# A change to a kernel

A Trainium2 kernel in Tile for eight cores. Each change is traced through the code before it is run; then its result is given, and at the end why.

## The inputs

From the reference program:

~~~python
D_MODEL = 1024
BATCH = 1
SEQ = 1024
DEPTH = 2
GRID_W = 64
CTX_LEN = 256
N_MIXERS = 2
D_FF = 4 * D_MODEL
N_MOD = 6
NORM_EPS = 1e-6
MLA_HEADS = 8
MLA_NOPE = 128
MLA_ROPE = 64
MLA_V = 128
MLA_Q_RANK = 384
MLA_KV_RANK = 256
ROPE_BASE = 10000.0
Q_BLOCK = 128
GLA_HEADS = 4
GLA_DK = D_MODEL // 2 // GLA_HEADS
GLA_DV = D_MODEL // GLA_HEADS
GLA_GATE_RANK = 16
GLA_TAU = 16.0
GLA_CHUNK = 64
kernel_name = 'hybrid_mla_gla_diffusion_trunk'
_drawn_inputs = setup_float32
def setup_float32(seed: int = 0) -> dict:
    key = jax.random.key(0)
    ks = jax.random.split(key, 32)
    D = D_MODEL
    n_a = (DEPTH + N_MIXERS - 1) // N_MIXERS
    n_b = DEPTH // N_MIXERS
    def nrm(k, shape, scale):
        return jax.random.normal(k, shape, jnp.float32) * scale
    return {
        'x': nrm(ks[0], (BATCH, SEQ, D), 1.0),
        'c': nrm(ks[1], (BATCH, D), 1.0),
        'ctx': nrm(ks[2], (BATCH, CTX_LEN, D), 1.0),
        'c_ctx': nrm(ks[3], (D,), 1.0),
        'ada_w': nrm(ks[4], (DEPTH, D, N_MOD * D), 0.5 * D ** -0.5),
        'ada_b': nrm(ks[5], (DEPTH, N_MOD * D), 0.02),
        'norm_g': 1.0 + nrm(ks[6], (DEPTH, 4, D), 0.02),
        'mlp_w1': nrm(ks[7], (DEPTH, D, D_FF), D ** -0.5),
        'mlp_w2': nrm(ks[8], (DEPTH, D_FF, D), D_FF ** -0.5),
        'mla_w_dq': nrm(ks[9], (n_a, D, MLA_Q_RANK), D ** -0.5),
        'mla_g_q': 1.0 + nrm(ks[10], (n_a, MLA_Q_RANK), 0.02),
        'mla_w_uq': nrm(ks[11], (n_a, MLA_Q_RANK, MLA_HEADS * (MLA_NOPE + MLA_ROPE)), MLA_Q_RANK ** -0.5),
        'mla_w_dkv': nrm(ks[12], (n_a, D, MLA_KV_RANK + MLA_ROPE), D ** -0.5),
        'mla_g_kv': 1.0 + nrm(ks[13], (n_a, MLA_KV_RANK), 0.02),
        'mla_w_ukv': nrm(ks[14], (n_a, MLA_KV_RANK, MLA_HEADS * (MLA_NOPE + MLA_V)), MLA_KV_RANK ** -0.5),
        'mla_w_o': nrm(ks[15], (n_a, MLA_HEADS * MLA_V, D), (MLA_HEADS * MLA_V) ** -0.5),
        'gla_w_q': nrm(ks[16], (n_b, D, GLA_HEADS * GLA_DK), D ** -0.5),
        'gla_w_k': nrm(ks[17], (n_b, D, GLA_HEADS * GLA_DK), D ** -0.5),
        'gla_w_v': nrm(ks[18], (n_b, D, GLA_HEADS * GLA_DV), D ** -0.5),
        'gla_w_r': nrm(ks[19], (n_b, D, GLA_HEADS * GLA_DV), D ** -0.5),
        'gla_w_gate1': nrm(ks[20], (n_b, 2, D, GLA_GATE_RANK), D ** -0.5),
        'gla_w_gate2': nrm(ks[21], (n_b, 2, GLA_GATE_RANK, GLA_HEADS * GLA_DK), GLA_GATE_RANK ** -0.5),
        'gla_b_gate': nrm(ks[22], (n_b, 2, GLA_HEADS * GLA_DK), 0.1),
        'gla_g_o': 1.0 + nrm(ks[23], (n_b, GLA_DV), 0.02),
        'gla_w_o': nrm(ks[24], (n_b, GLA_HEADS * GLA_DV, D), (GLA_HEADS * GLA_DV) ** -0.5),
    }
def setup_float32(seed=0):
    import zlib
    import numpy as np
    out = dict(_drawn_inputs(seed))
    spreads = {}
    factors = {'norm_g': 2.887, 'mla_g_q': 8.0, 'mla_g_kv': 6.382, 'gla_b_gate': 3.213, 'gla_g_o': 8.0}
    for name, (base, spread) in spreads.items():
        noise = np.random.default_rng([zlib.crc32(name.encode()), seed]).standard_normal(out[name].shape)
        drawn = base * np.exp(spread * noise) if base else spread * noise
        out[name] = jnp.asarray(drawn.astype(out[name].dtype))
    for name, factor in factors.items():
        out[name] = (out[name] * factor).astype(out[name].dtype)
    return out
def setup_inputs():
    return {k: jnp.asarray(v).astype(jnp.bfloat16) for k, v in setup_float32(0).items()}
~~~

## The kernel

This version passes the check below. Parts that the changes do not touch are left out, as marked.

~~~python
import contextlib
import numpy as np
import ml_dtypes
import concourse.bass as bass
from concourse import mybir
from concourse.libnrt import PhysicalAddress, get_dma_mask_from_physical, logical_to_physical_core_id
A8 = ("core_a", "core_b", "hbm")
bf = mybir.dt.bfloat16
f32 = mybir.dt.float32
u16 = mybir.dt.uint16
f16 = mybir.dt.float16
AF = mybir.ActivationFunctionType
Op = mybir.AluOpType
AX = mybir.AxisListType
GROUPS = [list(range(8))]
EPS = 1e-6
SC = (128 + 64) ** -0.5
def input_shard_spec():
    return {
        "x": (None, A8, None),
        "ctx": (None, A8, None),
        "ada_w": (None, None, A8),
        "ada_b": (None, A8),
        "mlp_w1": (None, None, A8),
        "mlp_w2": (None, A8, None),
        "mla_w_uq": (None, None, A8),
        "mla_w_ukv": (None, None, A8),
    }
def _consts():
    ident = np.eye(128, dtype=np.float32)
    ones = np.ones((128, 128), np.float32)
# ... lines 32 to 52 left out
def kernel(tc, ins, outs):
    nc = tc.nc
    V, A, G, T, SP = nc.vector, nc.scalar, nc.gpsimd, nc.tensor, nc.sync
# ... lines 56 to 60 left out
    SYNC = mybir.DependencyInfo(mybir.DependencyClass.Sync, mybir.DependencyReason.DATA)
    pid = SP.partition_id()
    def load(dst, src, after=None):
        i = SP.dma_start(out=dst, in_=src)
        if after is not None:
            tc.add_manual_dep(i.ins, after.ins.name, SYNC, reason="load order")
        return i
    def xchg(o, i, pat, kind):
        with tc.collective(replica_groups=GROUPS, shared_outs=[o], sems=1) as cc:
            (r,) = cc.sems
            inc = cc.remote_dma_broadcast_einops(o, i, remote_sem=r, **{kind: pat})
            cc.wait_inc(r, inc, acquire=[o])
    def mm(o, pairs):
        n = len(pairs)
        for idx, (l, r) in enumerate(pairs):
            last = T.matmul(o, lhsT=l, rhs=r, start=(idx == 0), stop=(idx == n - 1))
        return last
    with tc.sbuf_pool(name="wts", bufs=1) as W, tc.sbuf_pool(name="act", bufs=1) as P:
        ca = P.tile([128, 640], bf, name="ca")
        mpool = tc.sbuf_pool(name="mla", bufs=1, reuse_waits="tile")
        MP = mpool.__enter__()
        xl = MP.tile([128, 1024], bf, name="xl")
        xc = MP.tile([32, 1024], bf, name="xc")
        vecs = MP.tile([128, 128], bf, name="vecs")
        V.memset(vecs[:], 0.0)
        vc0 = MP.tile([16, 128], bf, name="vc0")
# ... lines 87 to 90 left out
        A.dma_start(out=vc0[8:16, :], in_=ins["c_ctx"][:].rearrange("(k p) -> k p", p=128))
        A.dma_start(out=vecs[16:80, :], in_=ins["norm_g"][:, :, :].rearrange("d n (k p) -> (d n k) p", p=128))
        A.dma_start(out=vecs[80:92, :], in_=ins["ada_b"][:, :].rearrange("d (k p) -> (d k) p", p=128))
        A.dma_start(out=vecs[92:95, :], in_=ins["mla_g_q"][0].rearrange("(k p) -> k p", p=128))
        A.dma_start(out=vecs[95:97, :], in_=ins["mla_g_kv"][0].rearrange("(k p) -> k p", p=128))
        A.dma_start(out=vecs[97:99, :], in_=ins["gla_g_o"][0].rearrange("(k p) -> k p", p=128))
        A.preload_act_table_set("natural_log_exp_and_others")
        ada = [W.tile([128, 8, 1024], bf, name="ada0", tag="w16", bufs=4)]
        def load_ada(t, d, after=None):
            src = ins["ada_w"][d].rearrange("(k p) c -> p k c", p=128)
            for q in range(4):
                load(t[:, 2 * q:2 * q + 2, 0:768], src[:, 2 * q:2 * q + 2, :], after)
        load_ada(ada[0], 0)
        wdkv = W.tile([128, 8, 512], bf, name="wdkv", tag="w8a", bufs=2)
        wdq = W.tile([128, 8, 512], bf, name="wdq", tag="w8a", bufs=2)
        load(wdkv[:, :, 0:320], ins["mla_w_dkv"][0].rearrange("(k p) c -> p k c", p=128))
        csk = P.tile([128, 160], f16, name="csk")
        load(csk[:, 0:128], cs_d[:, bass.ds(pid * 128, 128)])
        load(csk[:, 128:160], cs_d[:, 1024:1056])
        wukv = W.tile([128, 2, 256], bf, name="wukv")
        wuq = W.tile([128, 3, 256], bf, name="wuq")
        idf = P.tile([128, 128], f32, name="idf")
        idh = P.tile([128, 128], f16, name="idh")
        mgb = P.tile([128, 1024], f16, name="mgb")
        ident, ones, dup = ca[:, 0:128], ca[:, 128:256], ca[:, 256:384]
        eps = P.tile([128, 1], f32, name="eps")
        V.memset(eps[:], EPS)
        epsd = P.tile([128, 1], f32, name="epsd")
        V.memset(epsd[:], EPS / 256.0)
        oms = []
        for e_ in (18, 9, 10):
            om = P.tile([128, 128], bf, name=f"om{e_}")
            V.memset(om[:], 2.0 ** -e_)
            oms.append(om)
        one = P.tile([128, 1], f32, name="one")
        V.memset(one[:], 1.0)
        c80 = P.tile([128, 1], f32, name="c80")
        V.memset(c80[:], 80.0)
        def swap_cols(t_, base, kk):
            for b in range(4):
                G.tensor_copy(out=t_[:, 0:kk, base + 64 + 16 * b: base + 80 + 16 * b],
                              in_=t_[:, 0:kk, base + 16 * (b ^ 1): base + 16 * (b ^ 1) + 16])
        swap_cols(wdkv, 256, 8)
        V.tensor_copy(out=idf[:], in_=ident)
        V.tensor_copy(out=idh[:], in_=ident)
        xT = P.tile([128, 8, 160], f32, name="xT")
        vT = P.tile([128, 128], f32, name="vT")
        scT = P.tile([128, 8, 2], bf, name="scT")
        hT = P.tile([128, 8, 160], f16, name="hT")
        sq = P.tile([128, 8, 160], bf, name="sq")
        yq = P.tile([128, 8, 160], bf, name="yq")
        xy = P.tile([128, 8, 160], bf, name="xy")
        xS = P.tile([128, 8, 160], f16, name="xS")
        Sxx = P.tile([128, 160], f32, name="Sxx")
        tmp = P.tile([128, 8, 160], f16, name="tmp", tag="yg", bufs=2)
        mods = [None, None]
        def ada_mm(d, adat, psp):
            ps = psp.tile([128, 512], f32, name="b")
            for k in range(8):
                for j in range(6):
                    T.matmul(ps[:, 2 * j:2 * j + 2], lhsT=adat[:, k, j * 128:(j + 1) * 128], rhs=scT[:, k, :],
                             start=(k == 0 and j == 0), stop=(k == 7), skip_group_check=True)
            return ps
        def ada_loc(d, ps):
            mloc = P.tile([128, 6, 2], f32, name=f"mloc{d}")
            ml_i = V.tensor_tensor(out=mloc[:], in0=ps[:, 0:12].rearrange("p (j v) -> p j v", v=2),
                            in1=vT[:, 80 + 6 * d:86 + 6 * d].unsqueeze(2).to_broadcast([128, 6, 2]), op=Op.add)
            return mloc, ml_i
        def make_mod(d, mloc):
            M = P.tile([128, 8, 12], f32, name=f"M{d}")
# ... lines 161 to 163 left out
            def g(n):
                o = 16 + d * 32 + n * 8
                return vT[:, o:o + 8].unsqueeze(2).to_broadcast([128, 8, 2])
            for nm, sl, n, add in (("s1", 1, 0, 1.0), ("g1", 2, 1, 0.0), ("s2", 4, 2, 1.0), ("g2", 5, 3, 0.0)):
                t_ = P.tile([128, 8, 2], f32, name=f"{nm}_{d}")
# ... lines 169 to 174 left out
        def rstd_from(psp, sqs, n, inv, dt=f32, div=1.0, fill=None, keep=None):
            ps = psp.tile([128, 512], f32, name="b")
# ... lines 177 to 180 left out
            r = MP.tile([128, 160], f32, name="rstd", bufs=2)
# ... lines 182 to 187 left out
            rh = P.tile([128, 160], f16, name="rstdh", bufs=2)
            A.activation(out=rh[:, 0:n], in_=r[:, 0:n], func=AF.Exp, scale=-0.5)
            return rh
        def spread(src, n, mul=1.0):
            t_ = P.tile([128, 8, 160], f16, name="spread", bufs=3)
            G.tensor_scalar(out=t_[:, :, 0:128], in0=src[:, :, 0:1].to_broadcast([128, 8, 128]), scalar1=mul, scalar2=1.0,
                            op0=Op.mult, op1=Op.mult)
            if n > 128:
                G.tensor_scalar(out=t_[:, :, 128:160], in0=src[:, :, 1:2].to_broadcast([128, 8, 32]), scalar1=mul, scalar2=1.0,
                                op0=Op.mult, op1=Op.mult)
            return t_
        def post_part(ys, GB, SB, yg, ygs, n):
            for c0, nch, y in ys:
                c1 = c0 + nch
                A.activation(out=sq[:, c0:c1, 0:n], in_=y, func=AF.Square)
                V.tensor_tensor(out=yg[:, c0:c1, 0:n], in0=y, in1=GB[:, c0:c1, 0:n], op=Op.mult)
                if c1 == 8:
                    V.tensor_tensor(out=yq[:, c0:c1, 0:n], in0=yg[:, c0:c1, 0:n], in1=yg[:, c0:c1, 0:n], op=Op.mult)
                (V if c0 else G).tensor_tensor(out=xy[:, c0:c1, 0:n], in0=yg[:, c0:c1, 0:n], in1=xT[:, c0:c1, 0:n], op=Op.mult)
                if c1 < 8:
                    A.activation(out=yq[:, c0:c1, 0:n], in_=yg[:, c0:c1, 0:n], func=AF.Square)
                G.tensor_tensor(out=ygs[:, c0:c1, 0:n], in0=yg[:, c0:c1, 0:n], in1=SB[:, c0:c1, 0:n], op=Op.mult)
        last_h, last_e = [], []
        def resid(bank, wbank, groups, yg, ygs, BB, n, nw, mid=None):
            def wm(rhs, k):
                o = wbank()
                w = rhs.shape[1] * (rhs.shape[2] if len(rhs.shape) > 2 else 1)
                for _ in range(k):
                    T.matmul(o[:, 0:w], lhsT=ident, rhs=rhs, start=True, stop=True)
# ... lines 217 to 230 left out
            rh = P.tile([128, 160], f16, name="rstdh", bufs=2)
            r2 = P.tile([128, 160], f16, name="rstdh", bufs=2)
            t_ = P.tile([128, 160], f32, name="ssum", bufs=1)[:, 0:n]
# ... lines 234 to 236 left out
            def bc(v, a, b):
                return v[:, 0:n].unsqueeze(1).to_broadcast([128, b - a, n])
            def by_r(a, b):
                return V.tensor_tensor(out=ygs[:, a:b, 0:n], in0=ygs[:, a:b, 0:n], in1=bc(rh, a, b), op=Op.mult)
            def add_x(a, b):
                return V.tensor_tensor(out=ygs[:, a:b, 0:n], in0=ygs[:, a:b, 0:n], in1=xS[:, a:b, 0:n], op=Op.add)
            def by_r2(a):
                return V.tensor_tensor(out=ygs[:, a:a + 2, 0:n], in0=ygs[:, a:a + 2, 0:n], in1=bc(r2, a, a + 2), op=Op.mult)
            def to_h(a):
                i = V.tensor_tensor(out=hT[:, a:a + 2, 0:n], in0=ygs[:, a:a + 2, 0:n], in1=BB[:, a:a + 2, 0:n], op=Op.add)
                if nw or a < 4:
                    wm(hT[:, a:a + 2, 0:n], 3)
                return i
            tp = [t_, pst[2][:, 0:n], pst[1][:, 0:n], Sxx[:, 0:n], rh[:, 0:n]]
            def tt(o, a, b, op):
                return V.tensor_tensor(out=o, in0=a, in1=b, op=op)
            def norm2():
                i = V.tensor_scalar(out=t_, in0=t_, scalar1=EPS, scalar2=None, op0=Op.max)
                A.activation(out=t_, in_=t_, func=AF.Ln)
                last_e.append(A.activation(out=r2[:, 0:n], in_=t_, func=AF.Exp, scale=-0.5))
                wm(r2[:, 0:n], 4)
                return i
# ... lines 259 to 268 left out
            if nw:
                wm(hT[:, 6:8, 0:n], nw)
            def add_xT(k, after=lh, square=True):
                a = 4 * (k % 2)
                b = a + 4
                with tc.issue_after(after.ins):
                    if k < 2:
                        return V.tensor_tensor(out=yg[:, a:b, 0:n], in0=yg[:, a:b, 0:n], in1=bc(rh, a, b), op=Op.mult)
                    i = V.tensor_tensor(out=xT[:, a:b, 0:n], in0=xT[:, a:b, 0:n], in1=yg[:, a:b, 0:n], op=Op.add)
                if square:
                    A.activation(out=sq[:, a:b, 0:n], in_=xT[:, a:b, 0:n], func=AF.Square)
                return i
            return add_xT
        def sum_xx(pb, n):
            mm(pb[:, 0:n], [(ones, sq[:, c, 0:n]) for c in range(8)])
            A.activation(out=Sxx[:, 0:n], in_=pb[:, 0:n], func=AF.Identity, scale=1 / 1024, bias=eps[:, 0:1])
        def warm(psp, rhs, n, name="b", bufs=None):
            ps = psp.tile([128, 512], f32, name=name) if bufs is None else psp.tile([128, 512], f32, name=name, bufs=bufs)
            w = 1
            for d_ in rhs.shape[1:]:
                w *= d_
            for _ in range(n):
                T.matmul(ps[:, 0:w], lhsT=ident, rhs=rhs, start=True, stop=True)
        BANKS = [(0, 3), (3, 3), (6, 2)]
        wo = W.tile([128, 8, 1024], bf, name="wo", tag="w16", bufs=4)
        ada1 = W.tile([128, 8, 1024], bf, name="ada1", tag="w16", bufs=4)
        wm0 = W.tile([128, 8192], bf, name="wm0", tag="w16", bufs=4)
        w1 = wm0[:, 0:4096].rearrange("p (k c) -> p k c", k=8)
        w2 = wm0[:, 4096:8192].rearrange("p (k c) -> p k c", k=4)
        orv = P.tile([128, 8, 160], bf, name="orv")
        if True:
            csq = MP.tile([128, 1280], f16, name="csq")
            qT = MP.tile([128, 1280], f16, name="qT")
            qrT = MP.tile([128, 1280], f16, name="qrT")
            KT = MP.tile([128, 1280], f16, name="KT")
            Vt = MP.tile([128, 10, 128], bf, name="Vt")
            ckr = MP.tile([128, 8, 3, 160], f16, name="ckr")
            cqr = MP.tile([128, 8, 3, 160], f16, name="cqr")
            ckT = MP.tile([128, 3, 160], f16, name="ckT")
            cqT = MP.tile([128, 3, 160], f16, name="cqT")
            with tc.psum_pool(name="psA", bufs=8, reuse_waits="tile") as ps:
                pv = ps.tile([128, 1024], bf, name="b")
                T.transpose(pv[:, 0:16], vc0[:], ident[0:16, 0:16])
                cT = P.tile([128, 16], f32, name="cT")
                V.tensor_copy(out=cT[:], in_=pv[:, 0:16])
                sg = MP.tile([128, 16], f32, name="sg")
# ... lines 315 to 320 left out
                pxl = ps.tile([128, 1024], bf, name="b")
                pxc = ps.tile([128, 1024], bf, name="b")
# ... lines 323 to 330 left out
                pv = ps.tile([128, 1024], bf, name="b")
# ... lines 332 to 356 left out
                pk = ps.tile([128, 512], f32, name="b")
                for m in range(3):
                    mm(pk[:, m * 160:(m + 1) * 160], [(wdkv[:, k, m * 128:(m + 1) * 128], hT[:, k, :]) for k in range(8)])
                sqk = MP.tile([128, 3, 160], bf, name="sqk", bufs=2)
                A.activation(out=sqk[:, 0:2, :], in_=pk[:, 0:320].rearrange("p (m t) -> p m t", m=2), func=AF.Square)
                krs = MP.tile([128, 160], f16, name="krs")
                V.tensor_tensor(out=krs[:], in0=pk[:, 320:480], in1=csk[:], op=Op.mult)
                rk = rstd_from(ps, [sqk[:, 0, :], sqk[:, 1, :]], 160, 1.0 / 256)
                pkr = ps.tile([128, 512], f32, name="b")
# ... lines 366 to 371 left out
                pq = ps.tile([128, 512], f32, name="b")
                for m in range(3):
                    mm(pq[:, m * 160:(m + 1) * 160], [(wdq[:, k, m * 128:(m + 1) * 128], hT[:, k, :]) for k in range(8)])
                sqq = MP.tile([128, 3, 160], bf, name="sqk", bufs=2)
# ... lines 376 to 382 left out
                BLK = [(0, lambda t_, k: t_[:, 0:4, k, 0:128], 512), (512, lambda t_, k: t_[:, 4:8, k, 0:128], 512),
                       (1024, lambda t_, k: t_[:, 0:8, k, 128:160], 256)]
                for o0, f, n in BLK:
                    pb = ps.tile([128, 512], f32, name="b")
                    mm(pb[:, 0:n], [(wukv[:, k, 0:128], f(ckr, k)) for k in range(2)])
                    A.copy(out=KT[:, o0:o0 + n], in_=pb[:, 0:n])
                ckc = MP.tile([128, 2, 256], f16, name="ckc")
# ... lines 390 to 394 left out
                for j0, j1 in ((0, 4), (4, 8), (8, 10)):
                    pb = ps.tile([128, 512], f32, name="b")
# ... lines 397 to 400 left out
                for o0, f, n in BLK:
                    pb = ps.tile([128, 512], f32, name="b")
                    mm(pb[:, 0:n], [(wuq[:, k, 0:128], f(cqr, k)) for k in range(3)])
                    A.mul(out=qT[:, o0:o0 + n], in_=pb[:, 0:n], mul=SC)
                    pb = ps.tile([128, 512], f32, name="b")
# ... lines 406 to 411 left out
            def load_mlp(d, w1t, w2t, after):
                s1 = ins["mlp_w1"][d].rearrange("(k p) c -> p k c", p=128)
                s2 = ins["mlp_w2"][d].rearrange("(k p) c -> p k c", p=128)
                for q in range(2):
                    load(w1t[:, 4 * q:4 * q + 4, :], s1[:, 4 * q:4 * q + 4, :], after)
                for q in range(2):
                    load(w2t[:, 2 * q:2 * q + 2, :], s2[:, 2 * q:2 * q + 2, :], after)
            load_mlp(0, w1, w2, lastV)
            load_ada(ada1, 1, lastV)
            wk = W.tile([128, 8, 512], bf, name="wk", tag="w8a", bufs=2)
            wq = W.tile([128, 8, 512], bf, name="wq", tag="w8a", bufs=2)
            wv = W.tile([128, 8, 1024], bf, name="wv", tag="w16", bufs=4)
            wr = W.tile([128, 8, 1024], bf, name="wr", tag="w16", bufs=4)
            wgo = W.tile([128, 8, 1024], bf, name="wgo", tag="w16", bufs=4)
            wg1 = W.tile([128, 8, 48], bf, name="wg1")
            cg = W.tile([128, 775], f16, name="cg")
            load(cg[:], cg_d[:, :], lastV)
            wg2 = W.tile([64, 2, 512], bf, name="wg2")
            def load_nm(t_, nm, nq, after):
                src = ins[nm][0].rearrange("(k p) c -> p k c", p=128)
                s = 8 // nq
                for q in range(nq):
                    load(t_[:, s * q:s * q + s, :], src[:, s * q:s * q + s, :], after)
# ... lines 435 to 437 left out
            oT = MP.tile([128, 8, 160], bf, name="oT")
            with tc.psum_pool(name="psB", bufs=1, reuse_waits="tile") as ps:
                st_ = {}
                def scores(i):
                    lat = i < 8
                    qs = slice(i * 128, (i + 1) * 128)
                    S = ps.tile([128, 1536], f32, name="S", bufs=2)
# ... lines 445 to 451 left out
                    mx = MP.tile([128, 1], f32, name="mx", bufs=3)
                    V.tensor_reduce(out=mx[:], in_=S[:, 0:nk], axis=AX.X, op=Op.max, negate=True)
                    p = MP.tile([128, 1280], bf, name="p", bufs=3)
                    rs = MP.tile([128, 1], f32, name="rs", bufs=4)
# ... lines 456 to 458 left out
                def transposes(i):
                    p, rs, nj = st_[i]
                    pT = MP.tile([128, 1280], bf, name="pT", bufs=2)
                    for h0 in range(0, nj, 5):
                        h1 = min(nj, h0 + 5)
                        pp = ps.tile([128, 1024], bf, name="pt", bufs=2)
                        for j in range(h0, h1):
                            T.transpose(pp[:, (j - h0) * 128:(j - h0 + 1) * 128], p[:, j * 128:(j + 1) * 128], ident)
                        eng = V.tensor_copy if h0 == 0 else A.copy
                        eng(out=pT[:, h0 * 128:h1 * 128], in_=pp[:, 0:(h1 - h0) * 128])
                    return pT
                def pv_mul(i, pT, po):
                    p, rs, nj = st_[i]
                    ri = MP.tile([128, 1], f32, name="ri", bufs=3)
                    V.reciprocal(out=ri[:], in_=rs[:])
                    mm(po, [(pT[:, j * 128:(j + 1) * 128], Vt[:, (j if nj > 2 else 8 + j), :]) for j in range(nj)])
                    on = MP.tile([128, 128], bf, name="on", bufs=5)
                    A.activation(out=on[:], in_=po, func=AF.Copy, scale=ri[:, 0:1])
                    return on
                def out_t(idx, ons):
                    pot = ps.tile([128, 1024], bf, name="pt", bufs=2)
                    for j, on in enumerate(ons):
                        T.transpose(pot[:, j * 128:(j + 1) * 128], on[:], ident)
                    n = len(ons)
                    pv_ = pot[:, 0:n * 128]
                    if idx[0] >= 8:
                        V.tensor_copy(out=oT[:, :, 128:160], in_=pv_.rearrange("p (r t) -> p r t", r=8))
                    else:
                        V.tensor_copy(out=oT[:, idx[0]:idx[0] + n, 0:128], in_=pv_.rearrange("p (i t) -> p i t", i=n))
# ... lines 488 to 506 left out
        def mlp_f(BP, d, n, w1t):
            hgt = BP.tile([128, 10240], f16, name="hg", tag="big", bufs=2)
            hg = hgt[:, 0:64 * n].rearrange("p (q r c t) -> p q r c t", q=4, r=8, c=2)
            fT = BP.tile([128, 4, 8, 160], bf, name="fT")
            with tc.collective(replica_groups=GROUPS, shared_outs=[hg[:, q] for q in range(4)], sems=4) as cc:
                incs = [cc.remote_dma_broadcast_einops(hg[:, q], hT[:, 2 * q:2 * q + 2, 0:n], remote_sem=cc.sems[q],
                                                       repeat="R p c t -> S p R c t") for q in range(4)]
                with tc.psum_pool(name=f"psM{d}", bufs=8, reuse_waits="tile") as ps:
                    pf = [[ps.tile([128, 512], f32, name="b") for m in range(4)] for b in range(2)]
# ... lines 516 to 523 left out
                    def act2(o, p, i):
                        w = p.shape[1]
                        rl = BP.tile([128, 512], bf, name="rl", bufs=4)
                        if i % 4 < 3:
                            A.activation(out=rl[:, 0:w], in_=p, func=AF.Relu)
                        else:
                            V.tensor_scalar(out=rl[:, 0:w], in0=p, scalar1=0.0, scalar2=None, op0=Op.max)
                        rv = rl[:, 0:w].rearrange("p (r t) -> p r t", r=o.shape[1])
                        V.tensor_tensor(out=o, in0=rv, in1=rv, op=Op.mult)
# ... lines 533 to 535 left out
                    if n > 128:
                        for m in range(4):
                            pc = ps.tile([128, 512], f32, name="b")
# ... lines 539 to 542 left out
        def mlp_y0(BP, fT, w2t, post, tail):
            yp = BP.tile([128, 10240], bf, name="yp", tag="big", bufs=2)
            yr = BP.tile([128, 10240], bf, name="yr", tag="big", bufs=2)
            def view(t_, c0, nch):
                return t_[:, c0 * 1280:(c0 + nch) * 1280].rearrange("p (s c t) -> p s c t", s=8, c=nch)
            with tc.collective(replica_groups=GROUPS, shared_outs=[view(yr, *g) for g in BANKS], sems=3) as cc, \
                    tc.psum_pool(name="psY0", bufs=8, reuse_waits="tile") as ps:
                incs = []
                for gi, (c0, nch) in enumerate(BANKS):
                    yv = view(yp, c0, nch)
                    for c in range(nch):
                        for r0, nr, t0, t1 in ((0, 4, 0, 128), (4, 4, 0, 128), (0, 8, 128, 160)):
                            py = ps.tile([128, 512], f32, name="b")
# ... lines 556 to 563 left out
                with tc.issue_after(lasty.ins):
                    sum_xx(ps.tile([128, 512], f32, name="b"), 160)
                for gi, (c0, nch) in enumerate(BANKS):
                    yv = view(yr, c0, nch)
                    cc.wait_inc(cc.sems[gi], incs[gi], acquire=[yv])
                    pb = ps.tile([128, 512], f32, name="b")
                    mm(pb[:, 0:nch * 160], [(ident, yv[:, r, :, :]) for r in range(8)])
                    post(ps, c0, nch, pb[:, 0:nch * 160].rearrange("p (c t) -> p c t", t=160))
                return tail(lambda: ps.tile([128, 512], f32, name="b"))
        YB = [(0, 512), (512, 256), (768, 256)]
        def mlp_y1(BP, fT, w2t, post):
            yp = BP.tile([128, 10240], bf, name="yp", tag="big", bufs=2)
            yr = BP.tile([128, 10240], bf, name="yr", tag="big", bufs=2)
            def view(t_, c0, n):
                return t_[:, c0 * 8:(c0 + n) * 8].rearrange("p (s c) -> p s c", s=8)
            with tc.collective(replica_groups=GROUPS, shared_outs=[view(yr, *g) for g in YB], sems=3) as cc, \
                    tc.psum_pool(name="psY1", bufs=8, reuse_waits="tile") as ps:
                incs = []
                for gi, (c0, n) in enumerate(YB):
                    yv = view(yp, c0, n)
                    step = 512 // n
                    for s in range(0, 8, step):
                        py = ps.tile([128, 512], f32, name="b")
# ... lines 587 to 593 left out
                    if gi == 1:
                        yv = view(yr, *YB[0])
                        cc.wait_inc(cc.sems[0], incs[0], acquire=[yv])
                        yh = BP.tile([128, 4, 512], bf, name="yh")
                        pre = G.tensor_tensor(out=yh[:], in0=yv[:, 0:4, :], in1=yv[:, 4:8, :], op=Op.add)
                for gi, (c0, n) in enumerate(YB):
# ... lines 600 to 605 left out
                    pb = ps.tile([128, 512], f32, name="b")
                    mm(pb[:, 0:n], [(ident, yv[:, r, :]) for r in range(nr)])
                    post(ps, gi, c0, n, pb[:, 0:n])
        with tc.psum_pool(name="psC", bufs=8, reuse_waits="tile") as ps:
            yg = P.tile([128, 8, 160], f16, name="yg", tag="yg", bufs=2)
            ygs = P.tile([128, 8, 160], f16, name="ygs", tag="yg", bufs=2)
            for c0, nch in BANKS:
                pb = ps.tile([128, 512], f32, name="b")
# ... lines 614 to 618 left out
            b_ = lambda: ps.tile([128, 512], f32, name="b")
# ... lines 620 to 625 left out
        BP = bpool.__enter__()
# ... lines 627 to 632 left out
        dgs = BP.tile([128, 8, 128], f16, name="dgs")
# ... lines 634 to 643 left out
        yg = P.tile([128, 8, 160], f16, name="yg", tag="yg", bufs=2)
        ygs = P.tile([128, 8, 160], f16, name="ygs", tag="yg", bufs=2)
        def to_gla(b_):
            pbs = [b_(), b_()]
            def gain_rows():
                for hh in range(2):
                    mm(pbs[hh][:], [(ones, dgs[:, 4 * hh:4 * hh + 4, :])])
            f = resid(b_, b_, BANKS, yg, ygs, BB1, 160, 0, gain_rows)
            with tc.issue_after(last_e[-1].ins):
                for hh in range(2):
                    A.copy(out=mgb[:, hh * 512:(hh + 1) * 512], in_=pbs[hh][:])
            return f
        add_xT = mlp_y0(BP, fT, w2, lambda ps, c0, nch, pb: post_part([(c0, nch, pb)], GB2, SB1, yg, ygs, 160),
                        to_gla)
        wm1 = W.tile([128, 8192], bf, name="wm1", tag="w16", bufs=4)
# ... lines 659 to 663 left out
        with tc.sbuf_pool(name="gla", bufs=1, reuse_waits="tile") as Q:
            hg33 = Q.tile([64, 160], bf, name="hg33")
            V.memset(hg33[:], 1.0)
            aT = Q.tile([128, 8, 128], bf, name="aT")
            G.memset(aT[:], 0.0)
            ktok = Q.tile([128, 640], bf, name="ktok")
            vl = Q.tile([128, 1024], bf, name="vl")
            vc = Q.tile([128, 256], bf, name="vc")
            qd = Q.tile([128, 512], bf, name="qd")
            kd = Q.tile([128, 512], bf, name="kd")
            Es = Q.tile([128, 2, 16], f32, name="Es")
            qt = Q.tile([128, 8, 128], bf, name="qt")
            kt = Q.tile([128, 8, 128], bf, name="kt")
            Us = [Q.tile([128, 8, 130 + 2 * l], f32, name=f"Us{l}") for l in range(2)]
            Ur = [Q.tile([128, 8, 130 + 2 * l], f32, name=f"Ur{l}") for l in range(2)]
            ss = Q.tile([128, 8, 256], bf, name="ss")
            sr = Q.tile([128, 8, 256], bf, name="sr")
            rc = Q.tile([128, 1024], f32, name="rc")
            xtm = W.tile([128, 8, 512], bf, name="xtm", tag="w8a", bufs=2)[:].rearrange("p k c -> p (k c)")
            xtm, ygr, rtok = xtm[:, 0:2048].bitcast(f32), xtm[:, 2048:3072].bitcast(f16), xtm[:, 3072:3074].bitcast(f32)
            rsil = Q.tile([128, 1024], bf, name="rsil")
            with tc.psum_pool(name="psE", bufs=1, reuse_waits="tile") as ps:
                def bank():
                    return ps.tile([128, 512], f32, name="b", bufs=4)
                def wide():
                    return ps.tile([128, 1024], f32, name="z", bufs=2)
                hl, hc = (lambda k: hT[:, k, 0:128]), (lambda k: hT[:, k, 128:160])
                ph = bank()
                lph = mm(ph[0:48, 0:160], [(wg1[:, k, :], hT[:, k, :]) for k in range(8)])
# ... lines 693 to 701 left out
                for d in range(2):
# ... lines 703 to 707 left out
                    za = Q.tile([128, 640], f32, name="za", bufs=2)
# ... lines 709 to 713 left out
                for z, za in zs:
                    zm = Q.tile([128, 640], f16, name="zm", bufs=2)
                    with tc.issue_after(lxa.ins):
                        lxa = V.tensor_scalar(out=zm[:], in0=z[:, 0:640], scalar1=80.0, scalar2=0.0, op0=Op.add, op1=Op.min)
                    A.activation(out=za[:], in_=za[:], func=AF.Ln, bias=one[:, 0:1])
                    with tc.issue_after(lxa.ins):
                        lxa = V.tensor_tensor(out=zm[:], in0=zm[:], in1=za[:], op=Op.subtract)
                    g.append(zm)
                with tc.issue_after(zlast.ins):
                    pb = bank()
                    lk = mm(pb[:], [(hl(k), wk[:, k, :]) for k in range(8)])
                    A.copy(out=ktok[:, 0:512], in_=pb[:])
                def v_lat(hh):
                    pb = bank()
                    i = mm(pb[:], [(hl(k), wv[:, k, hh * 512:(hh + 1) * 512]) for k in range(8)])
                    V.tensor_copy(out=vl[:, hh * 512:(hh + 1) * 512], in_=pb[:])
                    return i
                with tc.issue_after(lk.ins):
                    lk = v_lat(0)
                psc = bank()
                ke = []
                for d in range(2):
                  with tc.issue_after(lk.ins):
                    z = wide()
                    mm(z[:, 0:512], [(cg[:, 256 * d:256 * d + 128], g[d][:, 0:512])])
                    lk = mm(z[:, 512:640], [(cg[:, 256 * d + 128:256 * d + 256], g[d][:, 512:640])])
                    E = Q.tile([128, 640], bf, name="E", bufs=2)
                    A.activation(out=E[:], in_=z[:, 0:640], func=AF.Exp, scale=1 / 16)
                    k_ = Q.tile([128, 640], bf, name=f"ke{d}")
                    lke = V.tensor_tensor(out=k_[:], in0=ktok[:], in1=E[:], op=Op.mult)
                    ke.append(k_)
                with tc.issue_after(lk.ins):
                    pb = bank()
                    for h in range(4):
                        lvc = mm(pb[32 * h:32 * h + 32, 0:256], [(hc(k), wv[:, k, h * 256:(h + 1) * 256]) for k in range(8)])
                    A.copy(out=vc[:], in_=pb[:, 0:256])
                for d in range(2):
                    for h in range(4):
                        mm(psc[:, 16 * d + 3 * h:16 * d + 3 * h + 3], [(g[d][:, h * 128:(h + 1) * 128], cg[:, 768:771])])
                    lastd = mm(psc[:, 16 * d + 12:16 * d + 16], [(g[d][:, 512:640], cg[:, 771:775])])
                A.activation(out=Es[:].rearrange("p d e -> p (d e)"), in_=psc[:, 0:32], func=AF.Exp, scale=1 / 16)
                EsL = Es[:, :, 0:12].rearrange("p d (h e) -> p h d e", e=3)
                EsC = Es[:, :, 12:16].rearrange("p d h -> p h d")
# ... lines 757 to 761 left out
                for l in range(2):
                    UV = Us[l][:, :, 0:128].bitcast(bf).rearrange("p (h v) (d c) -> p h d v c", v=2, d=2)
                    for h in range(4):
                        pb = bank()
                        for d in range(2):
                            if l == 0:
                                lu = mm(pb[:, 256 * d:256 * d + 256], [(ke[d][32 * h:32 * h + 32, 512:640], vc[32 * h:32 * h + 32, :])])
                            else:
                                mm(pb[:, 256 * d:256 * d + 256], [(ke[d][:, h * 128:(h + 1) * 128], vl[:, h * 256:(h + 1) * 256])])
                        o_, i_ = UV[:, h], pb[:].rearrange("p (d v c) -> p d v c", d=2, v=2)
                        if l or h % 2:
                            A.copy(out=o_, in_=i_)
                        else:
                            luv = V.tensor_copy(out=o_, in_=i_)
                    if l == 0:
                        with tc.issue_after(lu.ins):
                            v_lat(1)
                add_xT(3, add_xT(2, luv, False), False)
                with tc.collective(replica_groups=GROUPS, shared_outs=[Ur[0][:], Ur[1][:]], sems=2) as cc:
                    incs = [cc.remote_dma_broadcast_einops(Ur[l][:], Us[l][:], remote_sem=cc.sems[l], rearrange="R p S f -> S p R f")
                            for l in range(2)]
                    with tc.issue_after(cc.triggers[-1].ins):
                        G.tensor_tensor(out=xS[:, :, 0:128], in0=xT[:, :, 0:128], in1=SB3[:, :, 0:128], op=Op.mult)
                    Eb = {}
                    for d in range(2):
                        pb = bank()
                        for h in range(4):
                            mm(pb[:, h * 128:(h + 1) * 128], [(g[d][:, h * 128:(h + 1) * 128], cg[:, 512 + 128 * d:640 + 128 * d])])
                        for sg_ in (1.0, -1.0):
                            e_ = Q.tile([128, 512], bf, name="Eb", bufs=4)
                            A.activation(out=e_[:], in_=pb[:], func=AF.Exp, scale=sg_ / 16)
                            Eb[d, sg_] = e_
                    pr = wide()
                    def r_mm(hh):
                        for e in range(4 * hh, 4 * hh + 4):
                            mm(pr[:, e * 128:(e + 1) * 128], [(wr[:, k, e * 128:(e + 1) * 128], hl(k)) for k in range(8)])
                    def sig(hh):
                        x_ = rc[:, hh * 512:(hh + 1) * 512]
                        A.activation(out=x_, in_=pr[:, hh * 512:(hh + 1) * 512], func=AF.Relu, bias=c80[:, 0:1])
                        A.activation(out=x_, in_=x_, func=AF.Exp, scale=-1.0, bias=c80[:, 0:1])
                        A.activation(out=x_, in_=x_, func=AF.Ln, bias=one[:, 0:1])
                        A.activation(out=x_, in_=x_, func=AF.Exp, scale=-1.0)
# ... lines 804 to 812 left out
                    for l in range(2):
                        cc.wait_inc(cc.sems[l], incs[l], acquire=[Ur[l][:]])
                        UV = Ur[l][:, :, 0:128].bitcast(bf).rearrange("p r (d c) -> p r d c", d=2)
                        for i in range(8):
                            for d in range(2):
                                r = i if d == 0 else 7 - i
                                if l == 1:
                                    sd, sc_ = ss[:, r, d * 128:(d + 1) * 128], Ur[1][:, r, 130 + d:131 + d]
                                    if d == 0:
                                        with tc.issue_after(lss.ins):
                                            lss = A.activation(out=sd, in_=st[d], func=AF.Copy, scale=sc_)
                                    else:
# ... lines 825 to 831 left out
                                sn = Q.tile([128, 128], f32, name=f"st{d}", bufs=8)
                                lst = V.scalar_tensor_tensor(out=sn[:], in0=st[d], scalar=Ur[l][:, r, 128 + d:129 + d],
                                                       in1=UV[:, r, d, :], op0=Op.mult, op1=Op.add)
                                st[d] = sn[:]
                with tc.issue_after(lsg.ins):
                    G.tensor_tensor(out=sq[:, :, 0:128], in0=xT[:, :, 0:128], in1=xT[:, :, 0:128], op=Op.mult)
                with tc.issue_after(lss.ins):
                    A.copy(out=kd[:], in_=pkd[:])
                    sig(1)
                with tc.issue_after(lst.ins):
                    for t_, src, s_ in ((qt, qd, 1.0), (kt, kd, -1.0)):
                        for d in range(2):
                            V.tensor_tensor(out=t_[:, 4 * d:4 * d + 4, :].rearrange("p h t -> p (h t)"), in0=src[:],
                                            in1=Eb[d, s_ if d == 0 else -s_][:], op=Op.mult)
                    for d in range(2):
                        pa = bank()
                        for h in range(4):
                            mm(pa[:, h * 128:(h + 1) * 128], [(kt[:, 4 * d + h, :], qt[:, 4 * d + h, :])])
                        V.copy_predicated(out=aT[:, 4 * d:4 * d + 4, :],
                                          mask=ca[:, 384 + 128 * d:512 + 128 * d].bitcast(u16).unsqueeze(1).to_broadcast([128, 4, 128]),
                                          data=pa[:].rearrange("p (h t) -> p h t", h=4))
                    prv = pr[:].rearrange("p (h v t) -> p v h t", v=2, t=128)
                    for v in range(2):
                        for hh in range(2):
                            V.scalar_tensor_tensor(out=rsil[:].rearrange("p (h v t) -> p v h t", v=2, t=128)[:, v, 2 * hh:2 * hh + 2], in0=prv[:, v, 2 * hh:2 * hh + 2], scalar=vT[:, 97 + v:98 + v],
                                                   in1=rc[:].rearrange("p (h v t) -> p v h t", v=2, t=128)[:, v, 2 * hh:2 * hh + 2], op0=Op.mult, op1=Op.mult)
                po = wide()
                def out_mm(e, l, r, first=False):
                    T.matmul(po[:, e * 128:(e + 1) * 128], lhsT=l, rhs=r, start=first, stop=False, skip_group_check=True)
                for e in range(8):
                    h, vh = e // 2, e % 2
                    lv = vl[:, h * 256 + vh * 128:h * 256 + (vh + 1) * 128]
                    out_mm(e, lv, aT[:, h, :], e % 4 == 0)
                    out_mm(e, lv, aT[:, 4 + h, :])
                late = [bank() for _ in range(3)]
                mm(late[0][:, 0:128], [(ones, sq[:, c, 0:128]) for c in range(8)])
                for hh in range(2):
                    for m in range(4):
                        T.transpose(late[1 + hh][:, m * 128:(m + 1) * 128], xT[:, hh * 4 + m, 0:128], idf[:])
                xchg(sr[:], ss[:], "R p S f -> S p R f", "rearrange")
                sqo = Q.tile([128, 8, 128], bf, name="sqo")
                yv = Q.tile([128, 1024], bf, name="yv")
                ygl = Q.tile([128, 8, 128], bf, name="ygl")
                pn = bank()
                rn = Q.tile([128, 512], f32, name="rn")
                rnh = Q.tile([128, 512], bf, name="rnh")
                for e in range(8):
                    out_mm(e, sr[:, e, 0:128], qt[:, e // 2, :])
                    out_mm(e, sr[:, e, 128:256], qt[:, 4 + e // 2, :])
                for hh in range(2):
                    sl, s2_ = slice(hh * 512, hh * 512 + 512), slice(hh * 256, hh * 256 + 256)
                    A.activation(out=sqo[:, hh * 4:hh * 4 + 4, :].rearrange("p e t -> p (e t)"), in_=po[:, sl], func=AF.Square)
                    V.tensor_tensor(out=yv[:, sl], in0=po[:, sl], in1=rsil[:, sl], op=Op.mult)
                    for h in range(2 * hh, 2 * hh + 2):
                        mm(pn[:, h * 128:(h + 1) * 128], [(ones, sqo[:, 2 * h, :]), (ones, sqo[:, 2 * h + 1, :])])
                wz = wide()
                for k_ in range(4):
                    T.matmul(wz[:, 0:512], lhsT=ident, rhs=sqo[:, 4:8, :], start=True, stop=True)
                for hh in range(2):
# ... lines 891 to 893 left out
                    V.tensor_tensor(out=ygl[:, hh * 4:hh * 4 + 4, :].rearrange("p (h v) t -> p h v t", v=2),
                                    in0=yv[:, hh * 512:hh * 512 + 512].rearrange("p (h v t) -> p h v t", v=2, t=128),
                                    in1=rnh[:, s2_].rearrange("p (h t) -> p h t", h=2).unsqueeze(2).to_broadcast([128, 2, 2, 128]),
                                    op=Op.mult)
                with tc.issue_after(lrn.ins):
                    A.activation(out=Sxx[:, 0:128], in_=late[0][:, 0:128], func=AF.Identity, scale=1 / 1024, bias=eps[:, 0:1])
                    for hh in range(2):
                        A.copy(out=xtm[:, hh * 512:(hh + 1) * 512], in_=late[1 + hh][:])
                yg = P.tile([128, 8, 160], f16, name="yg", tag="yg", bufs=2)
                ygs = P.tile([128, 8, 160], f16, name="ygs", tag="yg", bufs=2)
                for hh in range(2):
                    pb = bank()
                    for m in range(4):
                        c = hh * 4 + m
# ... lines 908 to 910 left out
                def yg_rows():
                    pt_ = ps.tile([128, 1024], f16, name="b", bufs=4)
                    for c in range(8):
                        T.transpose(pt_[:, c * 128:(c + 1) * 128], yg[:, c, 0:128], idh[:])
                    ptok = bank()
                    mm(ptok[:, 0:1], [(sq[:, c, 0:128], oms[0][:, 0:1]) for c in range(8)])
                    rows.extend((pt_, ptok))
# ... lines 918 to 927 left out
        BP = bpool.__enter__()
        of = BP.tile([128, 1024], bf, name="of")
        ygt = BP.tile([128, 1024], f32, name="ygt")
        fT, _ = mlp_f(BP, 1, 128, w1b)
        s2 = BP.tile([128, 4], f32, name="s2")
        def fin(ps, gi, c0, n, pb):
            sc = BP.tile([128, 512], bf, name="sc", bufs=2)
            A.activation(out=sc[:, 0:n], in_=pb, func=AF.Square, accum_out=s2[:, gi:gi + 1])
            V.tensor_tensor(out=ygt[:, c0:c0 + n], in0=pb, in1=mgb[:, c0:c0 + n], op=Op.mult)
            if gi == 1:
                V.tensor_tensor(out=s2[:, 3:4], in0=s2[:, 0:1], in1=s2[:, 1:2], op=Op.add)
                V.tensor_scalar(out=s2[:, 3:4], in0=s2[:, 3:4], scalar1=1 / 1024, scalar2=EPS, op0=Op.mult, op1=Op.add)
        mlp_y1(BP, fT, w2b, fin)
        rt = BP.tile([128, 1], f32, name="rt")
        A.activation(out=rt[:], in_=s2[:, 2:3], func=AF.Ln, scale=1 / 1024, bias=s2[:, 3:4])
        A.activation(out=rt[:], in_=rt[:], func=AF.Exp, scale=-0.5)
        ogt = BP.tile([128, 10240], bf, name="og", tag="big", bufs=2)
        og = ogt[:, 0:8192].rearrange("p (q a c) -> p q a c", q=4, a=8)
        outr = out[0].rearrange("(r p) (q f) -> p q r f", p=128, q=4)
        PC = [(0, 128, 0), (0, 128, 1), (0, 128, 2), (0, 64, 3), (64, 128, 3)]
# ... lines 948 to 970 left out
~~~

## The check

Each version is built for the chip and then run in the instruction-level simulator with its race detector on. The run must end, and the outputs must be finite and agree with the reference within bounds. A version can fail by a data race, a semaphore race, a deadlock, NaN or inf, wrong values, a read of memory that it has not written, or a refusal by the build. The simulator fills memory that was never written with NaN and refuses most reads of bytes that still belong to an earlier tile. Tile gives a tile its slot at its first write; tiles of one tag take their slots in the order in which the code first writes them, while other ready work may be reordered; a deadlock over slots is found when the kernel is built.

## Change 1, to the kernel above

~~~diff
--- before.py
+++ after.py
@@ -670,7 +670,6 @@
             vl = Q.tile([128, 1024], bf, name="vl")
             vc = Q.tile([128, 256], bf, name="vc")
             qd = Q.tile([128, 512], bf, name="qd")
-            kd = Q.tile([128, 512], bf, name="kd")
             Es = Q.tile([128, 2, 16], f32, name="Es")
             qt = Q.tile([128, 8, 128], bf, name="qt")
             kt = Q.tile([128, 8, 128], bf, name="kt")
@@ -729,28 +728,28 @@
                     V.tensor_copy(out=vl[:, hh * 512:(hh + 1) * 512], in_=pb[:])
                     return i
                 with tc.issue_after(lk.ins):
-                    lk = v_lat(0)
-                psc = bank()
+                    pb = bank()
+                    for h in range(4):
+                        lk = mm(pb[32 * h:32 * h + 32, 0:256], [(hc(k), wv[:, k, h * 256:(h + 1) * 256]) for k in range(8)])
+                    A.copy(out=vc[:], in_=pb[:, 0:256])
+                psc, pv0 = bank(), bank()
                 ke = []
                 for d in range(2):
-                  with tc.issue_after(lk.ins):
-                    z = wide()
-                    mm(z[:, 0:512], [(cg[:, 256 * d:256 * d + 128], g[d][:, 0:512])])
-                    lk = mm(z[:, 512:640], [(cg[:, 256 * d + 128:256 * d + 256], g[d][:, 512:640])])
+                    with tc.issue_after(lk.ins):
+                        z = wide()
+                        mm(z[:, 0:512], [(cg[:, 256 * d:256 * d + 128], g[d][:, 0:512])])
+                        mm(z[:, 512:640], [(cg[:, 256 * d + 128:256 * d + 256], g[d][:, 512:640])])
+                        for h in range(4):
+                            mm(psc[:, 16 * d + 3 * h:16 * d + 3 * h + 3], [(g[d][:, h * 128:(h + 1) * 128], cg[:, 768:771])])
+                        lk = mm(psc[:, 16 * d + 12:16 * d + 16], [(g[d][:, 512:640], cg[:, 771:775])])
                     E = Q.tile([128, 640], bf, name="E", bufs=2)
                     A.activation(out=E[:], in_=z[:, 0:640], func=AF.Exp, scale=1 / 16)
                     k_ = Q.tile([128, 640], bf, name=f"ke{d}")
                     lke = V.tensor_tensor(out=k_[:], in0=ktok[:], in1=E[:], op=Op.mult)
                     ke.append(k_)
-                with tc.issue_after(lk.ins):
-                    pb = bank()
-                    for h in range(4):
-                        lvc = mm(pb[32 * h:32 * h + 32, 0:256], [(hc(k), wv[:, k, h * 256:(h + 1) * 256]) for k in range(8)])
-                    A.copy(out=vc[:], in_=pb[:, 0:256])
-                for d in range(2):
-                    for h in range(4):
-                        mm(psc[:, 16 * d + 3 * h:16 * d + 3 * h + 3], [(g[d][:, h * 128:(h + 1) * 128], cg[:, 768:771])])
-                    lastd = mm(psc[:, 16 * d + 12:16 * d + 16], [(g[d][:, 512:640], cg[:, 771:775])])
+                    with tc.issue_after(lk.ins):
+                        for k in range(4 * d, 4 * d + 4):
+                            lk = T.matmul(pv0[:], lhsT=hl(k), rhs=wv[:, k, 0:512], start=(k == 0), stop=(k == 7))
                 A.activation(out=Es[:].rearrange("p d e -> p (d e)"), in_=psc[:, 0:32], func=AF.Exp, scale=1 / 16)
                 EsL = Es[:, :, 0:12].rearrange("p d (h e) -> p h d e", e=3)
                 EsC = Es[:, :, 12:16].rearrange("p d h -> p h d")
@@ -774,6 +773,8 @@
                         else:
                             luv = V.tensor_copy(out=o_, in_=i_)
                     if l == 0:
+                        with tc.issue_after(luv.ins):
+                            V.tensor_copy(out=vl[:, 0:512], in_=pv0[:])
                         with tc.issue_after(lu.ins):
                             v_lat(1)
                 add_xT(3, add_xT(2, luv, False), False)
@@ -836,10 +837,9 @@
                 with tc.issue_after(lsg.ins):
                     G.tensor_tensor(out=sq[:, :, 0:128], in0=xT[:, :, 0:128], in1=xT[:, :, 0:128], op=Op.mult)
                 with tc.issue_after(lss.ins):
-                    A.copy(out=kd[:], in_=pkd[:])
                     sig(1)
                 with tc.issue_after(lst.ins):
-                    for t_, src, s_ in ((qt, qd, 1.0), (kt, kd, -1.0)):
+                    for t_, src, s_ in ((qt, qd, 1.0), (kt, pkd, -1.0)):
                         for d in range(2):
                             V.tensor_tensor(out=t_[:, 4 * d:4 * d + 4, :].rearrange("p h t -> p (h t)"), in0=src[:],
                                             in1=Eb[d, s_ if d == 0 else -s_][:], op=Op.mult)
@@ -858,16 +858,6 @@
                 po = wide()
                 def out_mm(e, l, r, first=False):
                     T.matmul(po[:, e * 128:(e + 1) * 128], lhsT=l, rhs=r, start=first, stop=False, skip_group_check=True)
-                for e in range(8):
-                    h, vh = e // 2, e % 2
-                    lv = vl[:, h * 256 + vh * 128:h * 256 + (vh + 1) * 128]
-                    out_mm(e, lv, aT[:, h, :], e % 4 == 0)
-                    out_mm(e, lv, aT[:, 4 + h, :])
-                late = [bank() for _ in range(3)]
-                mm(late[0][:, 0:128], [(ones, sq[:, c, 0:128]) for c in range(8)])
-                for hh in range(2):
-                    for m in range(4):
-                        T.transpose(late[1 + hh][:, m * 128:(m + 1) * 128], xT[:, hh * 4 + m, 0:128], idf[:])
                 xchg(sr[:], ss[:], "R p S f -> S p R f", "rearrange")
                 sqo = Q.tile([128, 8, 128], bf, name="sqo")
                 yv = Q.tile([128, 1024], bf, name="yv")
@@ -876,17 +866,24 @@
                 rn = Q.tile([128, 512], f32, name="rn")
                 rnh = Q.tile([128, 512], bf, name="rnh")
                 for e in range(8):
-                    out_mm(e, sr[:, e, 0:128], qt[:, e // 2, :])
+                    out_mm(e, sr[:, e, 0:128], qt[:, e // 2, :], e % 4 == 0)
                     out_mm(e, sr[:, e, 128:256], qt[:, 4 + e // 2, :])
+                for e in range(8):
+                    h, vh = e // 2, e % 2
+                    lv = vl[:, h * 256 + vh * 128:h * 256 + (vh + 1) * 128]
+                    out_mm(e, lv, aT[:, h, :])
+                    out_mm(e, lv, aT[:, 4 + h, :])
                 for hh in range(2):
                     sl, s2_ = slice(hh * 512, hh * 512 + 512), slice(hh * 256, hh * 256 + 256)
                     A.activation(out=sqo[:, hh * 4:hh * 4 + 4, :].rearrange("p e t -> p (e t)"), in_=po[:, sl], func=AF.Square)
                     V.tensor_tensor(out=yv[:, sl], in0=po[:, sl], in1=rsil[:, sl], op=Op.mult)
                     for h in range(2 * hh, 2 * hh + 2):
                         mm(pn[:, h * 128:(h + 1) * 128], [(ones, sqo[:, 2 * h, :]), (ones, sqo[:, 2 * h + 1, :])])
-                wz = wide()
-                for k_ in range(4):
-                    T.matmul(wz[:, 0:512], lhsT=ident, rhs=sqo[:, 4:8, :], start=True, stop=True)
+                late = [bank() for _ in range(3)]
+                mm(late[0][:, 0:128], [(ones, sq[:, c, 0:128]) for c in range(8)])
+                for hh in range(2):
+                    for m in range(4):
+                        T.transpose(late[1 + hh][:, m * 128:(m + 1) * 128], xT[:, hh * 4 + m, 0:128], idf[:])
                 for hh in range(2):
                     s2_ = slice(hh * 256, hh * 256 + 256)
                     A.activation(out=rn[:, s2_], in_=pn[:, s2_], func=AF.Ln, scale=1 / 256, bias=eps[:, 0:1])
~~~

### Trace

1. The diff, in order.
   - Q pool: the SBUF tile `kd` is dropped.
   - Gate section, tag "b" (4 banks): the `vc` product moves ahead of the E loop. `psc` and the new `pv0` are held together. The psc matmuls move into the d loop, and `pv0` takes k 0-3 at d=0 and k 4-7 at d=1. `v_lat(0)`, `lvc` and `lastd` go.
   - l==0 branch: `vl[:, 0:512]` is copied from `pv0` on VectorE.
   - `kt`: `src` becomes the PSUM tile `pkd`, and the copy into `kd` goes.
   - `po` (tag "z", two banks): the `sr` products come first with the start flag, the `vl`/`aT` products second.
   - `late` (three banks) moves after the `pn` loop, and `wz` goes.

2. Hidden names. `lvc`, `lastd` and `kd` have no reader in the printed lines after the change. Lines 757 to 761 and 804 to 812 are left out, so a use there cannot be excluded; a stale name would stop the build. The printed lines show `A.copy(out=kd[:], in_=pkd[:])` as the fill of `kd`, and that line is removed along with its only printed reader. Nothing printed supports a fault here, but some uncertainty remains.

3. `vc` moved early. The output is `pb[32 * h:32 * h + 32, 0:256]`, with `hc(k)` of 32 columns as the stationary operand and eight k steps. For h=0 the partitions are 0-31, for h=1 32-63, for h=3 96-127. Does the start at h=1 clear h=0's sums? The Trainium skill's PSUM page limits a first_mm clear to the quadrants written, and each h owns one quadrant. The operands `hT` and `wv` are the ones `v_lat(0)` would have read at this place. `A.copy(out=vc[:], ...)` reads all 128 partitions after all four h, and `vc` is first read in the l==0 loop. Each byte has its writer.

4. The d loop.
   - d=0: z gets columns 0-511 (bank 0) and 512-639 (bank 1); psc gets columns 0,3,6,9 with width 3, then 12-15. Then pv0 takes k=0 (start), 1, 2, 3.
   - d=1: psc columns 16-27 and 28-31; pv0 k=4 to 7, with stop at k=7.
   - Every psc item is one complete matmul, so a later start in the same bank clears only bits and leaves the finished data. `Es` reads 0:32, and all 32 columns are written.
   - Can a psc start clear the partial sum in pv0 between k=3 and k=4? `pv0` is a separate 512-fp32 tile and so a separate bank, and z is in tag "z". No clear reaches it.
   - pv0 multiplies `hl(k)` by `wv[:, k, 0:512]`, exactly v_lat(0)'s product, 128 by 512.

5. Queue order versus data. Each `issue_after(lk.ins)` binds the earlier TensorE instruction before `lk` is reassigned inside the block. The TensorE chain is: ktok product, vc, z/psc d=0, pv0 k0-3, z/psc d=1, pv0 k4-7. It needs `g[0]` and `g[1]`, which come from VectorE and ScalarE work on earlier z tiles. Do those wait on a later TensorE instruction? In the printed lines the zm work follows only `lxa`, `z` and `za`, all upstream. The two z slots come free when zm has read them. No cycle.

6. Tag "b" slots over this stretch. First writes: ktok pb, vc pb, psc, pv0, then the four l=0 banks, the v_lat(1) bank, and four l=1 banks. With psc and pv0 held, two slots remain for the ktok and vc banks. The first l=0 bank takes the slot freed by the ktok copy and the second that of the vc copy; both are ScalarE reads of finished matmuls. psc is released by the `Es` activation. pv0 is released by the new copy, which follows `luv`. In l=0, h=0 and h=2 use VectorE, so `luv` is h=2's copy. That copy needs the third l=0 bank, which psc's slot or h=0's released bank can give. Does the third l=0 bank need pv0's slot? No: three other slots rotate. The v_lat(1) bank and l=1 also go on after releases by copies that precede them. No slot deadlock.

7. `vl` readers. The l=1 products read `vl[:, h * 256:(h + 1) * 256]`: h=0 and 1 from 0:512, h=2 and 3 from 512:1024. The first half is now written by the copy inside `if l == 0`, the second by `v_lat(1)` right after; both are written in the code before the l=1 reads. Tile adds the waits. The name `luv` is bound by h=0 before its use.

8. `kt` from `pkd`. `V.tensor_tensor` has in0 in PSUM and in1 = `Eb[...]` in SBUF, with output `kt` in SBUF bf16. One PSUM tensor input is legal on VectorE; the shape is 512 on each side, since the old copy filled a [128,512] tile. `qd` remains in SBUF. The definition of `pkd` is hidden, but the old ScalarE copy stood after the scan and so already needed it live there. It now lives until two VectorE reads. If it is a "b" bank, the `pa` tiles need at most two of the three others. If it is wide, `po` waits only for those reads, which do not depend on `po`. Dropping one bf16 rounding makes the values no coarser.

9. `po` written bits. The old first matmul per bank was the aT one; the new one is `out_mm(e, sr[:, e, 0:128], qt[:, e // 2, :], e % 4 == 0)`.
   - e=0: starts bank 0, columns 0-127.
   - e=1 to 3: bits are clear, so the first write overwrites and the second adds.
   - e=4: starts bank 1.
   - e=7: columns 896-1023 overwrite, then add.
   Then each e adds two aT products with no start. Would a ready aT product run ahead of a start, since `vl` and `aT` exist before `sr` arrives? For each e it writes the same columns as the sr pair of that e, so it must follow them. Can e=1's sr product overtake e=0's start? Both need `sr` and `qt[0]` and become ready together, and the code issues the start first; two TensorE instructions on one bank keep queue order. All four terms of the sum are present.

10. Readers of `po`. The Square and `yv` lines read after both groups, and Tile orders TensorE, ScalarE and VectorE on one bank. `po` is first written after `xchg`; its z slot came from E's z, long read. `pr` holds the other slot until `rsil`, which does not need `po`. Removing `wz` frees pressure; its result was never read in the printed lines.

11. `late` moved. Tag "b" first writes now run pn, late0, late1, late2: four slots, after the two `pa` tiles are read by `copy_predicated`. pn needs `sqo`, which needs `po`, not a bank. Then the pb loop needs two slots: pn is released by the two Ln activations, late0 by the `Sxx` activation after `lrn`. Those ScalarE reads need only pn and late results. The pb tiles cannot block them, because ScalarE's work precedes any read of pb. `sq` is written by GpSimd earlier, and `xT` is final after `add_xT(3, ...)`. Any later write of `sq` comes after the late read in code and is ordered by Tile.

12. Weighing. The riskiest change is the reordered accumulation in `po`, closed by `e % 4 == 0` standing on the first product issued in each bank. Next is `pv0` held across the d loop, closed by its own bank and the three rotating slots. What remains is a hidden use of a removed name. The forecast is a pass.

Verdict before the run: it passes the check (chance of passing: 86 in 100).

### Result

The version passed the check.

## Why change 1 passed

A near version read memory that it had not written, or went out of bounds:

~~~text
concourse.bass_interp.WorkerFailure: Worker process crashed during simulation: 1 (exit code 1), 2 (exit code 1), 3 (exit code 1), 4 (exit code 1), 5 (exit code 1), 6 (exit code 1), 7 (exit code 1), 8 (exit code 1)
Worker 1 raised RuntimeError: Attempt to read data for sbuf tensor vl_1699 (id: 180) accessed memory that's potentially conflicting with
- yp_1383 (line 544, id: 168)
(The other workers' errors are in this exception's `raised`, and on stderr.)
~~~

From that version to this one:

~~~diff
--- before.py
+++ after.py
@@ -774,8 +774,8 @@
                             luv = V.tensor_copy(out=o_, in_=i_)
                     if l == 0:
+                        with tc.issue_after(luv.ins):
+                            V.tensor_copy(out=vl[:, 0:512], in_=pv0[:])
                         with tc.issue_after(lu.ins):
                             v_lat(1)
-                with tc.issue_after(luv.ins):
-                    luv = V.tensor_copy(out=vl[:, 0:512], in_=pv0[:])
                 add_xT(3, add_xT(2, luv, False), False)
                 with tc.collective(replica_groups=GROUPS, shared_outs=[Ur[0][:], Ur[1][:]], sems=2) as cc:
~~~

The place that could most easily have broken is the first half of `vl`. The change removes `v_lat(0)`, which filled `vl[:, 0:512]` before the products for `Us`, and keeps the product in PSUM as `pv0`. The l=1 matmuls read `vl[:, h * 256:(h + 1) * 256]`, so h=0 and h=1 need columns 0 to 511. The line that keeps this right is `V.tensor_copy(out=vl[:, 0:512], in_=pv0[:])` inside `if l == 0`, which the code writes before the l=1 trip begins.

The near version had that same copy after the whole l loop. Then only `v_lat(1)`, columns 512 to 1023, had written `vl` when l=1, h=0 read columns 0 to 255. Dependencies follow code order, so a copy written later is no source for that read. The message names this: a read of `vl_1699` in bytes potentially conflicting with `yp_1383`, the older tile whose bytes `vl` reuses. The message gives no reading instruction; in the printed lines only the l=1 products of h=0 and h=1 read columns 0 to 511 before the near version's copy.

The moved `po` products hold for a separate reason: `e % 4 == 0` stands on the first product of each bank, and by the Trainium skill's PSUM page a start clears that whole bank's bits.

On a chip. No chip run of this version is shown, and a pass in the simulator leaves that open.

The trace in hindsight. The forecast was right. Step 7 decided it: the first half is "written by the copy inside `if l == 0`", before the l=1 reads, which is exactly where the near version differs. Step 11 is true but incomplete: "after the two `pa` tiles are read" names the release of two of the four slots and leaves out `Eb`'s `pb` banks and any bank in the omitted lines; the two d trips take two banks, released after their Exp reads. Its finding stands. Step 8 rested on omitted lines for `pkd`, and step 2 for `kd`, `lvc` and `lastd`; the pass settles both doubts for the build and the simulator. The slot counts in step 6 are confirmed as far as no deadlock was found.

To carry over. When a tile's fill is delayed by parking its value in PSUM, list every read of each column range and check that the late copy is written in the code before the first of them, loop trip by loop trip.
